# A change to a kernel

A Trainium2 kernel in raw Bass. Each change is traced through the code before it is run; then its result is given, and at the end why.

## The inputs

From the reference program:

~~~python
D_MODEL = 1024
BATCH = 1
SEQ = 256
DEPTH = 1
DEC_BATCH = 8
DEC_SEQ = 4
PAST_LEN = 2048
PAGE_SIZE = 128
A_HEADS = 8
A_HEAD_DIM = 64
A_WIDTH = A_HEADS * A_HEAD_DIM
DILATED = ((128, 1), (512, 4), (2048, 16))
WIN_MAX = max(w for w, _ in DILATED)
QB = 128
POOL_WINDOWS = (2, 4, 8, 16)
POOL_GROUPS = len(POOL_WINDOWS)
B_WIDTH = D_MODEL - A_WIDTH
POOL_GROUP_DIM = B_WIDTH // POOL_GROUPS
POOL_STATE = max(POOL_WINDOWS) - 1
MIX_IN = 3 * A_WIDTH + B_WIDTH
MIX_OUT = A_WIDTH + B_WIDTH
N_MEM = 256
X_HEADS = 4
X_HEAD_DIM = D_MODEL // X_HEADS
X_WIDTH = X_HEADS * X_HEAD_DIM
N_EXPERTS = 32
TOP_K = 4
D_FF = D_MODEL
SWIGLU_LIMIT = 7.0
SWIGLU_ALPHA = 1.702
MOE_BLOCK = 128
N_BUCKETS = 32
REL_MAX_DIST = WIN_MAX
RMS_EPS = 1e-6
NEG = -1e30
kernel_name = 'hybrid_dilated_pool_moe_decode_step'
_drawn_inputs = setup_inputs
def setup_inputs(seed: int = 0) -> dict:
    key = jax.random.key(seed)
    ks = iter(jax.random.split(key, 32))
    def nrm(shape, scale=1.0):
        return jax.random.normal(next(ks), shape, jnp.float32) * scale
    def gain(shape):
        return 1.0 + nrm(shape, 0.05)
    lb = min(WIN_MAX, PAST_LEN)
    return {
        'x_prompt': nrm((BATCH, SEQ, D_MODEL)),
        'x_sample': nrm((DEC_BATCH, DEC_SEQ, D_MODEL)),
        'cache_k_win': nrm((DEPTH, DEC_BATCH, lb, A_HEADS, A_HEAD_DIM)),
        'cache_v_win': nrm((DEPTH, DEC_BATCH, lb, A_HEADS, A_HEAD_DIM)),
        'state_pool': nrm((DEPTH, DEC_BATCH, POOL_STATE, B_WIDTH)),
        'cache_mem_k': nrm((DEPTH, DEC_BATCH, N_MEM, X_HEADS, X_HEAD_DIM)),
        'cache_mem_v': nrm((DEPTH, DEC_BATCH, N_MEM, X_HEADS, X_HEAD_DIM)),
        'mem_prompt': nrm((BATCH, N_MEM, D_MODEL)),
        'rel_bias': nrm((N_BUCKETS, A_HEADS), 0.5),
        'g_mix': gain((DEPTH, D_MODEL)),
        'w_in': nrm((DEPTH, D_MODEL, MIX_IN), D_MODEL ** -0.5),
        'w_pool': nrm((DEPTH, POOL_GROUPS, POOL_GROUP_DIM, POOL_GROUP_DIM), POOL_GROUP_DIM ** -0.5),
        'pool_scale': gain((DEPTH, B_WIDTH)),
        'w_out': nrm((DEPTH, MIX_OUT, D_MODEL), MIX_OUT ** -0.5),
        'g_mem': gain((DEPTH, D_MODEL)),
        'g_x': gain((DEPTH, D_MODEL)),
        'w_xq': nrm((DEPTH, D_MODEL, X_WIDTH), D_MODEL ** -0.5),
        'w_xk': nrm((DEPTH, D_MODEL, X_WIDTH), D_MODEL ** -0.5),
        'w_xv': nrm((DEPTH, D_MODEL, X_WIDTH), D_MODEL ** -0.5),
        'w_xo': nrm((DEPTH, X_WIDTH, D_MODEL), X_WIDTH ** -0.5),
        'g_ff': gain((DEPTH, D_MODEL)),
        'w_router': nrm((DEPTH, D_MODEL, N_EXPERTS), D_MODEL ** -0.5),
        'b_router': nrm((DEPTH, N_EXPERTS), 0.01),
        'w_gate_up': nrm((DEPTH, N_EXPERTS, D_MODEL, 2 * D_FF), D_MODEL ** -0.5),
        'b_gate_up': nrm((DEPTH, N_EXPERTS, 2 * D_FF), 0.01),
        'w_down': nrm((DEPTH, N_EXPERTS, D_FF, D_MODEL), D_FF ** -0.5),
        'b_down': nrm((DEPTH, N_EXPERTS, D_MODEL), 0.01),
        'g_final': gain((D_MODEL,)),
    }
def setup_inputs(seed=0):
    import zlib
    import numpy as np
    out = dict(_drawn_inputs(seed))
    spreads = {}
    factors = {'g_x': 3.142, 'b_gate_up': 8.0, 'b_down': 8.0}
    for name, (base, spread) in spreads.items():
        noise = np.random.default_rng([zlib.crc32(name.encode()), seed]).standard_normal(out[name].shape)
        drawn = base * np.exp(spread * noise) if base else spread * noise
        out[name] = __import__('jax').numpy.asarray(drawn.astype(out[name].dtype))
    for name, factor in factors.items():
        out[name] = (out[name] * factor).astype(out[name].dtype)
    return out
~~~

## The kernel

This version passes the check below. Parts that the changes do not touch are left out, as marked.

~~~python
import math
from contextlib import ExitStack
import concourse.bass as bass
import numpy as np
from concourse import mybir
P = 128
D = 1024
KC = D // P
SEQ, DEC_B, DEC_T = 256, 8, 4
NS = DEC_B * DEC_T
T = SEQ + NS
TOK = [(0, P), (P, P), (SEQ, NS)]
PAST = 2048
HEADS, HD = 8, 64
AW = HEADS * HD
NMEM, XH, XHD = 256, 4, 256
POOLW = (2, 4, 8, 16)
STATE = max(POOLW) - 1
EXPERTS, TOPK = 32, 4
CAP = 64
ROUNDS = -(-T // CAP)
STEPS = EXPERTS * ROUNDS
LOT = 4
NTAB = STEPS + 4
FAR = float(2 ** 20)
NEG = -1e30
EPS = 1e-6
BUCKETS = 32
TOEP = 384
def buckets(dist):
    half = BUCKETS // 2
    n = np.maximum(dist, 1).astype(np.float32)
    large = half + (np.log(n / np.float32(half)) / np.float32(math.log(PAST / half))
                    * np.float32(BUCKETS - half)).astype(np.int32)
    return np.where(dist < half, dist, np.minimum(large, BUCKETS - 1))
def bias_rows(dist, add):
    d = np.asarray(dist)
    out = np.zeros((BUCKETS + 1, d.size), np.float32)
    out[buckets(np.clip(d, 0, PAST)), np.arange(d.size)] = 1.0
    out[BUCKETS] = add
    return out
def constants():
# ... lines 43 to 52 left out
    kb, kt = np.arange(NS)[:, None] // DEC_T, np.arange(NS)[:, None] % DEC_T
    qb, qt = np.arange(NS)[None, :] // DEC_T, np.arange(NS)[None, :] % DEC_T
    fresh_mask = np.where((kb == qb) & (kt <= qt), np.where(kt == qt, math.log(3.0), 0.0), NEG)
    first = np.array([[1.0 / min(i + 1, w) for i in range(16)] for w in POOLW])
    n = np.arange(NTAB)
# ... lines 58 to 65 left out
    return {
# ... lines 67 to 70 left out
        "c_first": np.tile(first.reshape(1, 64), (P, 1)).astype(np.float32),
        "c_ident": np.eye(P, dtype=np.float32),
        "c_before": (p[:, None] < p[None, :]).astype(np.float32),
        "c_iota": np.tile(np.arange(CAP, dtype=np.float32), (P, 2)),
        "c_expert": (np.arange(96)[:, None] % 32 == n[None, :] % 32).astype(np.float32),
    }
def build(nc, i, o):
    f32, bf16, u32, i32 = mybir.dt.float32, mybir.dt.bfloat16, mybir.dt.uint32, mybir.dt.int32
    ALU, ACT, AX = mybir.AluOpType, mybir.ActivationFunctionType, mybir.AxisListType
    ds = bass.ds
    ctx = ExitStack()
    with ctx:
        def sb(name, shape, dt=f32):
            return ctx.enter_context(nc.sbuf_tensor(name, shape, dt))
        def sem(name):
            return ctx.enter_context(nc.semaphore(name))
        toep_dram = nc.dram_tensor("toep_dram", (P, HEADS, TOEP), f32, kind="Internal").ap()
# ... lines 88 to 119 left out
        UP = STATE + SEQ
# ... lines 121 to 124 left out
        US = STATE + DEC_T
# ... lines 126 to 131 left out
        before = mkTf[:, 256:384]
# ... lines 133 to 141 left out
        S_ = [small[:, 128 * s:128 * s + 96].rearrange("p (k t h) -> p k t h", k=3, t=DEC_T) for s in range(2)]
# ... lines 143 to 165 left out
        xkept = [wf[:, 12288 + 1024 * s:13312 + 1024 * s] for s in range(2)]
        logit = att[:, 4096:4192].rearrange("p (t n) -> p t n", n=EXPERTS)
        top = att[:, 4192:4216].rearrange("p (t n) -> p t n", n=8)
        idxf = att[:, 4216:4240].rearrange("p (t n) -> p t n", n=8)
        gate = sb("gate", [P, 3, TOPK])
        hot = att[:, 4240:4624].rearrange("p (t k n) -> p t k n", k=TOPK, n=EXPERTS)
        msk = att[:, 4624:4720].rearrange("p (t n) -> p t n", n=EXPERTS)
        gmat = att[:, 4720:4816].rearrange("p (t n) -> p t n", n=EXPERTS)
        posn = att[:, 4816:4912].rearrange("p (t n) -> p t n", n=EXPERTS)
        prodr = att[:, 4912:5296].rearrange("p (t k n) -> p t k n", k=TOPK, n=EXPERTS)
        gT = att[0:EXPERTS, 5336:5336 + T]
        brow = att[0:1, 5632:5664]
        cntf = att[0:1, 5664:5665]
        table = att[:, 5760:5760 + 3 * NTAB].rearrange("p (t n) -> p t n", n=NTAB)
        expert1 = att[0:96, 6260:6260 + NTAB]
        parts = att[0:96, 6912:7936].bitcast(bf16)
        braw = att[0:96, 8000:10048]
        bdn = scr[0:EXPERTS, 0:D]
        onehot = att[:, 0:384].rearrange("p (t n) -> p t n", n=2 * CAP)
        xe = [att[:, 8000 + 1024 * s:9024 + 1024 * s].rearrange("p (k n) -> p k n", n=2 * CAP) for s in range(2)]
        gc, uc, gu, sg = (att[:, 512 * s:512 * s + 512] for s in (1, 2, 3, 4))
        aT = att[:, 2560:3072].rearrange("p (j h n) -> p j h n", j=4, h=2)
        ye = att[:, 3072:3584]
        pick = att[0:96, 3776:3808].bitcast(bf16)
        gated = att[:, 3808:4192].rearrange("p (t n) -> p t n", n=2 * CAP)
        back = att[:, 4240:4240 + T]
        gfin = mvf[:, 0:D]
        taf, tbf = (a[:, :, :].rearrange("p k n -> p (k n)") for a in (ta, tb))
        xout = [taf[:, 0:D], taf[:, D:2 * D], tbf[:, 0:D]]
        TURN = 7
        bank = [ctx.enter_context(nc.psum_tensor(f"bank{b}", [P, 512], f32)) for b in range(8)]
        sx_bank = bank[7]
        jobs = []
        def add(*name):
            jobs.append(name)
        add("bias_w"), add("bias_f")
        for t in range(3):
            for h in range(2):
                add("tr1", t, h)
        for t in range(2):
            for c in range(3):
                add("qkv", t, c)
            for h in range(4):
                add("toep", 4 * t + h)
        add("qkv", 2)
        for c in range(4):
            add("u", c)
        for t in range(3):
            add("trq", t), add("trk", t)
        add("fresh", 0), add("fresh", 1)
        add("state"), add("utp"), add("uts")
        for g in range(4):
            add("pool", g)
        COPIES = [7, 1, 1, 1, 1, 1, 1, 1, 2, 5, 2, 2, 7]
        ROUND_AT = {3: 1, 6: 2}
        UNITS = [(hp, qt) for hp in range(4) for qt in range(2)]
        add("s", 0, 0), add("s", 0, 1)
        FILL = {(b, lot): [] for b in range(DEC_B) for lot in range(2)}
        for t in range(2):
            for h in range(2):
                FILL[0, t].append(("trm", t, h))
                FILL[1 + t, h].append(("mk", t, h))
                FILL[3, t].append(("trmk", t, h))
                FILL[4 + t, h].append(("mv", t, h))
        add("k8t", 0), add("qb", 0, 0), add("qb", 0, 1), add("s8", 0)
        for b in range(DEC_B):
            add("qb", b, 2), add("pt", b)
            if b >= 2:
                add("pvt", b - 2)
            for f in FILL[b, 0]:
                add(*f)
            add("qb", b, 3), add("o", b)
            if b + 1 < DEC_B:
                add("s", b + 1, 0), add("s", b + 1, 1)
            if b + 1 < DEC_B:
                add("qb", b + 1, 0), add("qb", b + 1, 1)
            if b:
                add("pv", b - 1)
            if b + 1 < DEC_B:
                add("k8t", b + 1)
            for f in FILL[b, 1]:
                add(*f)
            if b + 1 < DEC_B:
                add("s8", b + 1)
        add("pvt", DEC_B - 2), add("pv", DEC_B - 1), add("pvt", DEC_B - 1)
        add("out", 0, 0), add("out", 0, 1), add("out", 1, 0), add("out", 1, 1), add("out", 2)
        for b in range(2):
            for m in range(2):
                add("trck", b, m, 0), add("trck", b, m, 1)
        for t in range(3):
            add("tr2", t, 0), add("tr2", t, 1)
        for c in range(8):
            add("xq", c)
        for b in range(2, DEC_B):
            for m in range(2):
                add("trck", b, m, 0), add("trck", b, m, 1)
        XUNITS = [(hp, qt) for hp in range(2) for qt in range(2)]
        add("xs", 0)
        for u in range(4):
            if u + 1 < 4:
                add("xs", u + 1)
            add("xpt", u), add("xo_", u)
        add("xpts")
        for g in range(2):
            for h in range(2):
                add("pvx", g, h)
        for g in range(2):
            add("pvxt", g)
        add("xo", 0, 0), add("xo", 0, 1), add("xo", 1, 0), add("xo", 1, 1)
        add("tr3", 0, 0), add("tr3", 0, 1), add("xo", 2), add("tr3", 1, 0), add("tr3", 1, 1), add("route", 0)
        add("tr3", 2, 0), add("tr3", 2, 1), add("route", 1), add("route", 2)
        for t in range(3):
            add("pos", t)
        add("count"), add("trg")
        for t in range(3):
            add("bd", t, 0), add("bd", t, 1)
        number = {name: n for n, name in enumerate(jobs)}
        assert len(number) == len(jobs)
        bank_full = [sem(f"bank_full{b}") for b in range(TURN)]
        bank_free = [sem(f"bank_free{b}") for b in range(TURN)]
        def place(name):
            n = number[name]
            return n % TURN, n // TURN
        def take(pe, *name):
            b, use = place(name)
            if use:
                pe.wait_ge(bank_free[b], use)
            return bank[b], bank_full[b]
        def product(eng, *name):
            b, use = place(name)
            eng.wait_ge(bank_full[b], use + 1)
            return bank[b], bank_free[b]
        def read_out(eng, *name):
            b, use = place(name)
            eng.wait_ge(bank_free[b], use + 1)
        loaded = {}
        def load(eng, name, out, in_):
            eng.dma_start(out, in_).then_inc(loaded[name], 16)
        for n in ("x0", "x1", "x2", "rel", "cbias", "cfresh", "cfirst", "ident", "before", "iota", "gcol", "wr",
                  "state", "wpool", "pscale", "toep", "mem", "expert", "diag", "xdiag", "braw0", "braw1", "braw2", "brow", "bdn",
                  "gfin"):
            loaded[n] = sem(f"loaded_{n}")
        wide_in = [sem(f"wide_in{k}") for k in range(KC)]
        slim_in = [sem(f"slim_in{k}") for k in range(KC)]
        wide_used = sem("wide_used")
        slim_used = sem("slim_used")
        k_in = [sem("k_in0"), sem("k_in1")]
        v_in = sem("v_in")
        late_k, late_v = sem("late_k"), sem("late_v")
        ck_in = [sem(f"ck_in{s}") for s in range(4)]
# ... lines 316 to 357 left out
        BACK = [(0, 0), (2, None), (0, 1), (1, 0), (1, 1)]
        KEEP = PAST - DEC_T
# ... lines 360 to 365 left out
        def swap(ap):
            return ap.rearrange("p a b -> p b a")
        w_in = i["w_in"][0].rearrange("(k p) n -> k p n", p=P)
        def wch(name):
            return i[name][0].rearrange("(k p) n -> k p n", p=P)
        SLIM = ["w_xk", "w_xv", "w_out", "w_xq", "w_xo"]
        SLIM_LAST = [("mk", 1, 1), ("mv", 1, 1), ("out", 2), ("xq", 7), None]
# ... lines 373 to 390 left out
            def copy(n):
                for _ in range(n):
                    dst, src = pieces.pop(0)
                    sp.dma_start(dst, src).then_inc(stored["copies"], 16)
            def slim_round(r):
                if r:
                    b, use = place(SLIM_LAST[r - 1])
                    sp.wait_ge(bank_full[b], use + 1)
                src = wch(SLIM[r])
                for k in range(KC):
                    sp.dma_start(slim[:, k, :], src[k]).then_inc(slim_in[k], 16)
# ... lines 402 to 412 left out
            def window(dst, cache, b, s):
                src = cache[0, b]
                sp.dma_start(dst[:, 0:4, :], src[PAST - 512:PAST].rearrange("(p t) h d -> p t (h d)", p=P)).then_inc(s, 16)
                sp.dma_start(dst[:, 4:8, :], src.rearrange("(p t) h d -> p t (h d)", p=P)[:, 0:4, :]).then_inc(s, 16)
# ... lines 417 to 437 left out
            def cache_mem(dst, name, b, s):
                sp.dma_start(dst, i[name][0, b].rearrange("(m p) h d -> p m (h d)", p=P)).then_inc(s, 16)
# ... lines 440 to 475 left out
            def step0():
                sp.wait_ge(wide_used, 8)
                for k in range(KC):
                    sp.dma_start(wide[:, k, :], i["w_gate_up"][0, 0, k * P:(k + 1) * P, :]).then_inc(wide_in[k], 16)
                copy(COPIES.pop(0))
                sp.wait_ge(slim_used, 8)
                for k in range(KC):
                    sp.dma_start(slim[:, k, :], i["w_down"][0, 0, k * P:(k + 1) * P, :]).then_inc(slim_in[k], 16)
            def step(e, n):
                for k in range(KC):
                    sp.wait_ge(wide_used, 8 * n + k + 1)
                    sp.dma_start(wide[:, k, :], i["w_gate_up"][0, ds(e, 1), k * P:(k + 1) * P, :]
                                 .rearrange("e p n -> p (e n)")).then_inc(wide_in[k], 16)
                for k in range(KC):
                    sp.wait_ge(slim_used, 8 * n + k + 1)
                    sp.dma_start(slim[:, k, :], i["w_down"][0, ds(e, 1), k * P:(k + 1) * P, :]
                                 .rearrange("e p n -> p (e n)")).then_inc(slim_in[k], 16)
# ... lines 493 to 512 left out
            def link(ins):
                step[0] += 1
                ins.then_inc(pool_done, 1)
                pool.wait_ge(pool_done, step[0])
# ... lines 517 to 562 left out
        def _(act):
            A = nc.scalar.activation
            step = [0]
            def link(ins):
                step[0] += 1
                ins.then_inc(act_done, 1)
                act.wait_ge(act_done, step[0])
            def root(col, n, src, junk, wait_eps=False):
                link(A(junk, src, ACT.Square, accum_out=meansq[0:n, col:col + 1]))
                A(stat[0:n, col:col + 1], meansq[0:n, col:col + 1], ACT.Sqrt, bias=eps[0:n, :], scale=1.0 / D).then_inc(squares, 1)
# ... lines 573 to 606 left out
            act.wait_ge(toep_out, 32)
            for g in range(4):
                ps, s = product(act, "pool", g)
                A(tb[:, 4 + g, :], ps[:, 0:T], ACT.Copy, scale=pscale[:, g:g + 1]).then_inc(s, 1)
            def unit_exp(u):
                nk = P * (UNITS[u][1] + 1)
                act.wait_ge(summed, 2 * u + 2)
                for h in range(2):
                    A(lg[u % 2][:, h, 0:nk], lg[u % 2][:, h, 0:nk], ACT.Exp, bias=stat[:, 8 + 4 * (u % 2) + h:9 + 4 * (u % 2) + h],
                      accum_out=stat[:, 10 + 4 * (u % 2) + h:11 + 4 * (u % 2) + h]).then_inc(expd, 1)
            def unit_pt(u):
                w = 2 * P * (UNITS[u][1] + 1)
                ps, s = product(act, "pt", u)
                A(pT[u % 2].rearrange("p c n -> p (c n)")[:, 0:w], ps[:, 0:w], ACT.Copy).then_inc(s, 1)
            def unit_out(u):
                hp, qt = UNITS[u]
                ps, s = product(act, "o", u)
                A(tb[:, hp, P * qt:P * qt + P], ps[:, 0:P], ACT.Copy).then_inc(s, 1)
            act.wait_ge(loaded["mem"], 16)
            for t in range(2):
                root(3 + t, P, hn[:, t, :], mkTf[:, 0:D] if t == 0 else mkTf[:, D:2 * D])
            def fill(name):
                kind, t, h = name
                ps, s = product(act, *name)
                if kind == "trm":
                    for c in range(4):
                        ins = A(ta[:, 4 * h + c, P * t:P * t + P], ps[:, P * c:P * c + P], ACT.Copy,
                                scale=gcol[:, 1, 4 * h + c:4 * h + c + 1])
                    ins.then_inc(s, 1)
                elif kind == "mk":
                    A(hn[:, t, 512 * h:512 * h + 512], ps[:, :], ACT.Copy).then_inc(s, 1)
                elif kind == "trmk":
                    A(mkT[:, 4 * h:4 * h + 4, P * t:P * t + P], ps[:, :].rearrange("p (c n) -> p c n", n=P), ACT.Copy).then_inc(s, 1)
                else:
                    A(mv[:, t, 512 * h:512 * h + 512], ps[:, :], ACT.Copy).then_inc(s, 1)
            def sample_exp(b):
                act.wait_ge(shifted, b + 1)
                A(pr[:, :, :, :], pp[:, :, :, :], ACT.Exp).then_inc(sexp, 1)
            def sample_out(b):
                ps, s = product(act, "pvt", b)
                c0 = SEQ + DEC_T * b
                A(tb[:, 0:4, c0:c0 + DEC_T], ps[:, 0:16].rearrange("p (c t) -> p c t", t=DEC_T), ACT.Copy).then_inc(s, 1)
            def late_rows(win, done):
                for s in range(4):
                    ins = A(win[32 * s:32 * s + 32, 8, :], win[96:128, s, :], ACT.Copy)
                ins.then_inc(done, 1)
            def late_keys(b):
                act.wait_ge(k_in[b % 2], 32 * (b // 2 + 1))
                late_rows(kwin[b % 2], late_k)
            def late_values(b):
                act.wait_ge(v_in, 32 * (b + 1))
                late_rows(vwin, late_v)
            def late_turned(b):
                ps, s = product(act, "k8t", b)
                A(lateT, ps[:, :], ACT.Copy).then_inc(s, 1)
            late_keys(0), late_turned(0)
            unit_exp(0)
            for b in range(DEC_B):
                unit_pt(b)
                if b >= 2:
                    sample_out(b - 2)
                if b:
                    sample_exp(b - 1)
                    late_values(b - 1)
                for f in FILL[b, 0]:
                    fill(f)
                unit_out(b)
                if b + 1 < DEC_B:
                    unit_exp(b + 1)
                    late_keys(b + 1), late_turned(b + 1)
                for f in FILL[b, 1]:
                    fill(f)
            sample_out(DEC_B - 2)
            late_values(DEC_B - 1)
            sample_exp(DEC_B - 1)
            sample_out(DEC_B - 1)
            act.wait_ge(stored["mk"], 16)
            act.wait_ge(stored["pool"], 48)
            for t, (t0, n) in enumerate(TOK):
                for part in ([("out", t, 0), ("out", t, 1)] if t < 2 else [("out", 2)]):
                    read_out(act, *part)
                root(5 + t, n, x[0:n, t, :], hn[0:n, t, :])
            def keys_in(b):
                for m in range(2):
                    ps, s = product(act, "trck", b, m, 0)
                    A(ktm[b % 2][:, 0:4, P * m:P * m + P], ps[:, :].rearrange("p (c n) -> p c n", n=P), ACT.Copy).then_inc(s, 1)
            act.wait_ge(stored["kv"], 64)
            keys_in(0), keys_in(1)
            for c in range(8):
                ps, s = product(act, "xq", c)
                A(tb[:, c, :], ps[:, 0:T], ACT.Copy, scale=XHD ** -0.5).then_inc(s, 1)
            for b in range(2, DEC_B):
                act.wait_ge(xs_part, b - 1)
                keys_in(b)
            act.wait_ge(xmax_in, 1)
            A(px, sx_bank[:, 0:NMEM], ACT.Exp, bias=stat[:, 40:41], accum_out=stat[:, 41:42]).then_inc(xexp, 1)
            for u, (hp, qt) in enumerate(XUNITS):
                act.wait_ge(summed, 17 + u)
                ps, _ = product(act, "xs", u)
                for h in range(2):
                    ins = A(lg[u % 2][:, h, :], ps[:, 256 * h:256 * h + 256], ACT.Exp, bias=stat[:, 8 + 4 * (u % 2) + h:9 + 4 * (u % 2) + h],
                            accum_out=stat[:, 10 + 4 * (u % 2) + h:11 + 4 * (u % 2) + h])
                    if h == 0:
                        ins.then_inc(expd, 1)
                    else:
                        b_, _u = place(("xs", u))
                        ins.then_inc(bank_free[b_], 1)
                ps, s = product(act, "xpt", u)
                A(pT[u % 2].rearrange("p c n -> p (c n)"), ps[:, :], ACT.Copy).then_inc(s, 1)
                ps, s = product(act, "xo_", u)
                A(ta[:, 4 * hp:4 * hp + 4, P * qt:P * qt + P], ps[:, :].rearrange("p (c n) -> p c n", n=P), ACT.Copy).then_inc(s, 1)
            ps, s = product(act, "xpts")
            for m in range(2):
                ins = A(pxT[:, m, :, 0:16].rearrange("p b (h t) -> p b h t", t=DEC_T),
                        ps[:, P * m:P * m + P].rearrange("p (h b t) -> p b h t", b=DEC_B, t=DEC_T), ACT.Copy)
            ins.then_inc(s, 1)
            for g in range(2):
                ps, s = product(act, "pvxt", g)
                A(ta[:, :, SEQ + 16 * g:SEQ + 16 * g + 16], ps[:, 0:128].rearrange("p (c n) -> p c n", n=16), ACT.Copy).then_inc(s, 1)
            for t, (t0, n) in enumerate(TOK):
                for part in ([("xo", t, 0), ("xo", t, 1)] if t < 2 else [("xo", 2)]):
                    read_out(act, *part)
                root(16 + t, n, x[0:n, t, :], hn[0:n, t, :])
            act.wait_ge(toph, 1)
            for t, (t0, n) in enumerate(TOK):
                A(gate[0:n, t, :], top[0:n, t, 0:4], ACT.Exp, bias=stat[0:n, 20 + t:21 + t], accum_out=stat[0:n, 24 + t:25 + t]).then_inc(gexp, 1)
            ps, s = product(act, "trg")
            A(gT, ps[0:EXPERTS, 0:T], ACT.Copy).then_inc(s, 1)
            act.wait_ge(most_in, 1)
            crowd = act.value_load(most[0:1, 0:1], min_val=0, max_val=T)
            for name in [("bd", t, h) for t in range(3) for h in range(2)]:
                read_out(act, *name)
            act.sem_inc(y_read, 1)
            def step_(n):
                act.wait_ge(gc_in, n + 1)
                A(sg, gc, ACT.Sigmoid, scale=1.702).then_inc(sg_in, 1)
                act.wait_ge(at_full, n + 1)
                A(aT.rearrange("p j h n -> p (j h n)"), bank_t[:, :], ACT.Copy).then_inc(at_in, 1)
                act.wait_ge(back_full, n + 1)
                A(back, bank_b[:, 0:T], ACT.Copy).then_inc(back_in, 1)
                act.wait_ge(slim_used, 8 * n + 16)
                A(ye, bank_y[:, :], ACT.Copy).then_inc(y_read, 1)
# ... lines 749 to 758 left out
        def _(dve):
            V = nc.vector
            step = [0]
            def link(ins):
                step[0] += 1
                ins.then_inc(dve_done, 1)
                dve.wait_ge(dve_done, step[0])
            def inverse_root(col, n, count):
                dve.wait_ge(squares, count)
                r, v, w = stat[0:n, col:col + 1], meansq[0:n, col:col + 1], meansq[0:n, 40:41]
                V.tensor_scalar(v, v, 1.0 / D, EPS, ALU.mult, ALU.add)
                link(V.reciprocal(r, r))
                link(V.tensor_tensor(w, r, r, ALU.mult))
                link(V.tensor_tensor(w, w, v, ALU.mult))
                link(V.tensor_scalar(w, w, -0.5, 1.5, ALU.mult, ALU.add))
                link(V.tensor_tensor(r, r, w, ALU.mult))
            def norm(col, n, src, dst, count):
                inverse_root(col, n, count)
                V.tensor_scalar(dst, src, stat[0:n, col:col + 1], None, ALU.mult).then_inc(normed, 1)
            def gained(name, dst, g, tiles=(0, 1, 2)):
                for t in tiles:
                    t0, n = TOK[t]
                    for h in range(2):
                        ps, s = product(dve, name, t, h)
                        V.tensor_tensor(dst[:, 4 * h:4 * h + 4, t0:t0 + n], ps[:, :].rearrange("p (c n) -> p c n", n=P)[:, :, 0:n],
                                        gcol[:, g, 4 * h:4 * h + 4].unsqueeze(2).broadcast_to([P, 4, n]), ALU.mult).then_inc(s, 1)
# ... lines 785 to 838 left out
                V.scalar_tensor_tensor(out=dT[:, g, SEQ:T].rearrange("p (b t) -> p b t", t=DEC_T), in0=ss_[:, :, STATE:US], scalar=1.0 / w,
                                       in1=uS[:, g, :, STATE:US], op0=ALU.mult, op1=ALU.subtract)
                link(V.tensor_tensor(stat[:, 48:64], sp_[:, STATE:STATE + 16], cfirst[:, g, :], ALU.mult))
                link(V.tensor_tensor(dT[:, g, 0:16], stat[:, 48:64], uP[:, g, STATE:STATE + 16], ALU.subtract))
                dve.sem_inc(pooled, 1)
            dve.wait_ge(loaded["toep"], 16)
            def logits(u):
                hp, qt = UNITS[u]
                nk = P * (qt + 1)
                if u >= 2:
                    b_, use = place(("pt", u - 2))
                    dve.wait_ge(bank_full[b_], use + 1)
                for h in range(2):
                    ps, s = product(dve, "s", u, h)
                    V.tensor_tensor(lg[u % 2][:, h, 0:nk], ps[:, 0:nk], bias[:, 2 * hp + h, SEQ - nk:SEQ], ALU.add).then_inc(s, 1)
                for h in range(2):
                    read_out(dve, "s", u, h)
                    c = 8 + 4 * (u % 2) + h
                    V.tensor_reduce(stat[:, c:c + 1], lg[u % 2][:, h, 0:nk], AX.X, ALU.max, negate=True).then_inc(summed, 1)
            def share(u, n, nk):
                c = 10 + 4 * (u % 2)
                link(V.reciprocal(stat[:, c:c + 2], stat[:, c:c + 2]))
                V.tensor_tensor(lg[u % 2][:, :, 0:nk], lg[u % 2][:, :, 0:nk],
                                stat[:, c:c + 2].unsqueeze(2).broadcast_to([P, 2, nk]), ALU.mult).then_inc(scaled, 1)
            for g in range(4):
                b_, use = place(("pool", g))
                dve.wait_ge(bank_full[b_], use + 1)
            logits(0)
            for t in range(2):
                norm(3 + t, P, hn[:, t, :], hn[:, t, :], 4 + t)
            def shift(b):
                dve.wait_ge(gmax, b + 1)
                s = S_[b % 2]
                V.tensor_tensor(pp[:, 0:3, :, :].rearrange("p k t h -> p k (t h)"), s.rearrange("p k t h -> p k (t h)"),
                                gm.unsqueeze(1).broadcast_to([P, 3, 32]), ALU.subtract)
                link(V.tensor_tensor(pp[0:NS, 3, :, :].rearrange("p t h -> p (t h)"), bfr[:, b, :, :].rearrange("p t h -> p (t h)"),
                                     gm[0:NS, :], ALU.subtract))
                dve.sem_inc(shifted, 1)
            def sums(b):
                dve.wait_ge(sexp, b + 1)
                V.tensor_reduce(zs, pr[:, :, :, :].rearrange("p k t h -> p (t h) k"), AX.X, ALU.add).then_inc(zpart, 1)
            def shares(b):
                dve.wait_ge(zall, b + 1)
                link(V.reciprocal(zz, zz))
                V.tensor_tensor(pr[:, :, :, :].rearrange("p k t h -> p k (t h)"), pr[:, :, :, :].rearrange("p k t h -> p k (t h)"),
                                zz.unsqueeze(1).broadcast_to([P, 4, 32]), ALU.mult).then_inc(prob, 1)
            def keep(b):
                if b:
                    b_, use = place(("pvt", b - 1))
                    dve.wait_ge(bank_full[b_], use + 1)
                else:
                    dve.wait_ge(loaded["diag"], 16)
                ps, s = product(dve, "pv", b)
                V.tensor_tensor(kept, ps[:, :], own[:, 0:AW], ALU.mult).then_inc(s, 1)
            for b in range(DEC_B):
                dve.wait_ge(expd, 2 * b + 2)
                share(b, b + 1, P * (UNITS[b][1] + 1))
                dve.wait_ge(k_in[b % 2], 32 * (b // 2 + 1))
                ps, s = product(dve, "s8", b)
                V.tensor_tensor(S_[b % 2][:, 2, :, :].rearrange("p t (c h) -> p t c h", h=2), ps[:, 0:32].rearrange("p (c t h) -> p t c h", c=4, h=2),
                                bsw[:, 2, :, :].rearrange("p t (c h) -> p t c h", h=2), ALU.add).then_inc(s, 1)
                kw = kwin[b % 2]
                for t in range(DEC_T):
                    ps, s = product(dve, "qb", b, t)
                    pair = kw[:, 0:8, :].rearrange("p (k s) n -> p k s n", k=2)[:, :, t, :]
                    V.tensor_tensor(prod, pair, ps[:, :].unsqueeze(1).broadcast_to([P, 2, AW]), ALU.mult).then_inc(s, 1)
                    read_out(dve, "qb", b, t)
                    link(V.tensor_reduce(S_[b % 2][:, 0:2, t, :], prod.rearrange("p k (h d) -> p k h d", d=HD), AX.X, ALU.add))
                    if b and t < 3:
                        (shift, sums, shares)[t](b - 1)
                    if b >= 2 and t == 0:
                        keep(b - 2)
                    if t == 2 and b + 1 < DEC_B:
                        logits(b + 1)
                s = S_[b % 2]
                link(V.tensor_tensor(s[:, 0:2], s[:, 0:2], bsw[:, 0:2, :, :], ALU.add))
                link(V.tensor_reduce(mx, s.rearrange("p k t h -> p (t h) k"), AX.X, ALU.max))
                V.tensor_tensor(mx[0:NS, :], mx[0:NS, :], bfr[:, b, :, :].rearrange("p t h -> p (t h)"), ALU.max).then_inc(scored, 1)
            shift(DEC_B - 1), keep(DEC_B - 2), sums(DEC_B - 1), shares(DEC_B - 1), keep(DEC_B - 1)
            def residual(name, t):
                if t < 2 or name == "bd":
                    n = TOK[t][1]
                    for h in range(2):
                        ps, s = product(dve, name, t, h)
                        dst = x[0:n, t, 512 * h:512 * h + 512]
                        V.tensor_tensor(dst, dst, ps[0:n, :], ALU.add).then_inc(s, 1)
                    return
                ps, s = product(dve, name, 2)
                for h in range(2):
                    dst = x[0:NS, 2, 512 * h:512 * h + 512]
                    ins = V.tensor_tensor(dst, dst, ps[NS * h:NS * h + NS, :], ALU.add)
                ins.then_inc(s, 1)
            for t, (t0, n) in enumerate(TOK):
                residual("out", t)
                norm(5 + t, n, x[0:n, t, :], hn[0:n, t, :], 6 + t)
            dve.wait_ge(stored["kv"], 64)
            def keys_in(b):
                for m in range(2):
                    ps, s = product(dve, "trck", b, m, 1)
                    V.tensor_copy(ktm[b % 2][:, 4:8, P * m:P * m + P], ps[:, :].rearrange("p (c n) -> p c n", n=P)).then_inc(s, 1)
            keys_in(0), keys_in(1)
            gained("tr2", ta, 2)
            link(V.memset(qm, 0.0))
            for c in range(8):
                read_out(dve, "xq", c)
            for b in range(DEC_B):
                ins = V.tensor_copy(qm.rearrange("p (c b n) -> p c b n", c=KC, b=DEC_B)[:, :, b, DEC_T * b:DEC_T * b + DEC_T],
                                    tb[:, :, SEQ + DEC_T * b:SEQ + DEC_T * b + DEC_T])
            ins.then_inc(qm_in, 1)
            for b in range(2, DEC_B):
                dve.wait_ge(xs_part, b - 1)
                keys_in(b)
            dve.wait_ge(xs_full, 1)
            V.tensor_reduce(stat[:, 40:41], sx_bank[:, 0:NMEM], AX.X, ALU.max, negate=True).then_inc(xmax_in, 1)
            dve.wait_ge(xexp, 1)
            link(V.reciprocal(stat[:, 41:42], stat[:, 41:42]))
            V.tensor_scalar(px, px, stat[:, 41:42], None, ALU.mult).then_inc(xprob, 1)
            V.memset(pxT.rearrange("p m b n -> p (m b n)"), 0.0).then_inc(xprob, 1)
            def xmax(u):
                if u >= 2:
                    b_, use = place(("xpt", u - 2))
                    dve.wait_ge(bank_full[b_], use + 1)
                ps, _ = product(dve, "xs", u)
                c = 8 + 4 * (u % 2)
                V.tensor_reduce(stat[:, c:c + 2], ps[:, :].rearrange("p (h n) -> p h n", n=NMEM), AX.X, ALU.max, negate=True).then_inc(summed, 1)
            xmax(0)
            for u in range(4):
                if u + 1 < 4:
                    xmax(u + 1)
                read_out(dve, "xs", u)
                dve.wait_ge(expd, 17 + u)
                share(u, 9 + u, NMEM)
            dve.wait_ge(loaded["xdiag"], 16)
            for g in range(2):
                for h in range(2):
                    ps, s = product(dve, "pvx", g, h)
                    V.tensor_tensor(xkept[g][:, 512 * h:512 * h + 512], ps[:, :], xown[:, 512 * h:512 * h + 512], ALU.mult).then_inc(s, 1)
            def largest(t):
                n = TOK[t][1]
                ps, s = product(dve, "route", t)
                V.tensor_copy(logit[0:n, t, :], ps[0:n, 0:EXPERTS]).then_inc(s, 1)
                read_out(dve, "route", t)
                link(V.max(top[0:n, t, :], logit[0:n, t, :]))
                V.max_index(idx[0:n, t, :], top[0:n, t, :], logit[0:n, t, :])
                link(V.tensor_scalar(stat[0:n, 20 + t:21 + t], top[0:n, t, 0:1], -1.0, None, ALU.mult))
# ... lines 984 to 1008 left out
            def pair_onehot(n):
                for t, (t0, m) in enumerate(TOK):
                    for a in range(2):
                        ins = V.tensor_scalar(onehot[0:m, t, CAP * a:CAP * a + CAP], iota[0:m, 0:CAP], table[0:m, t, ds(n + a, 1)],
                                              None, ALU.is_equal)
                ins.then_inc(onehot_in, 2)
# ... lines 1015 to 1031 left out
            def evac_xe(half, buf):
                V.tensor_tensor(xe[buf][:, 4 * half:4 * half + 4, :], bank_x[:, :].rearrange("p (k n) -> p k n", n=2 * CAP),
                                gcol[:, 3, 4 * half:4 * half + 4].unsqueeze(2).broadcast_to([P, 4, 2 * CAP]), ALU.mult).then_inc(xe_in, 1)
# ... lines 1035 to 1103 left out
        def _(pe):
            M = nc.tensor.matmul
            TR = nc.tensor.transpose
# ... lines 1107 to 1120 left out
            def transposes(name, count, tiles=(0, 1, 2)):
                for t in tiles:
                    t0, n = TOK[t]
                    pe.wait_ge(normed, count + t)
                    for h in range(2):
                        ps, s = take(pe, name, t, h)
                        for c in range(4):
                            ins = TR(ps[:, P * c:P * c + n], hn[0:n, t, 512 * h + P * c:512 * h + P * c + P], ident[0:n, 0:n])
                        ins.then_inc(s, 1)
# ... lines 1130 to 1189 left out
            def scores(u):
                hp, qt = UNITS[u]
                nk = P * (qt + 1)
                for h in range(2):
                    ps, s = take(pe, "s", u, h)
                    r = slice(64 * h, 64 * h + 64)
                    M(ps[:, 0:nk], qT[r, hp, P * qt:P * qt + P], kT[r, hp, 0:nk], start=True, stop=True).then_inc(s, 1)
# ... lines 1197 to 1199 left out
            def turned(u):
                hp, qt = UNITS[u]
                pe.wait_ge(scaled, u + 1)
                ps, s = take(pe, "pt", u)
                for h in range(2):
                    for c in range(qt + 1):
                        z = P * ((qt + 1) * h + c)
                        ins = TR(ps[:, z:z + P], lg[u % 2][:, h, P * c:P * c + P], ident[:, :])
                ins.then_inc(s, 1)
            def unit_values(u):
                hp, qt = UNITS[u]
                read_out(pe, "pt", u)
                ps, s = take(pe, "o", u)
                for h in range(2):
                    for c in range(qt + 1):
                        hd = 64 * (2 * hp + h)
                        ins = M(ps[64 * h:64 * h + 64, 0:P], vn[:, c, hd:hd + 64], pT[u % 2][:, (qt + 1) * h + c, :], start=c == 0, stop=c == qt)
                ins.then_inc(s, 1)
            def rows_times(name, t, left, n, t0, halves=2):
                if name in ("out", "xo") and t == 2:
                    ps, s = take(pe, name, 2)
                    for k in range(KC):
# ... lines 1222 to 1232 left out
                            ins.then_inc(tk[h][1], 1)
            round_ = [1]
            def fill(name):
                kind, t, h = name
                if kind == "trm":
                    pe.wait_ge(normed, 4 + t)
                    ps, s = take(pe, *name)
                    for c in range(4):
                        ins = TR(ps[:, P * c:P * c + P], hn[:, t, 512 * h + P * c:512 * h + P * c + P], ident[:, :])
                    ins.then_inc(s, 1)
                elif kind in ("mk", "mv"):
                    if h == 0:
                        read_out(pe, "trm", t, 0), read_out(pe, "trm", t, 1)
                    ps, s = take(pe, *name)
                    for k in range(KC):
                        if t == 0 and h == 0:
                            pe.wait_ge(slim_in[k], 16 if kind == "mk" else 32)
                        ins = M(ps[:, :], ta[:, k, P * t:P * t + P], slim[:, k, 512 * h:512 * h + 512], start=k == 0, stop=k == KC - 1)
                    ins.then_inc(s, 1)
                else:
                    read_out(pe, "mk", t, h)
                    ps, s = take(pe, *name)
                    for c in range(4):
                        ins = TR(ps[:, P * c:P * c + P], hn[:, t, 512 * h + P * c:512 * h + P * c + P], ident[:, :])
                    ins.then_inc(s, 1)
            def values(b):
                pe.wait_ge(prob, b + 1)
                pe.wait_ge(v_in, 32 * (b + 1))
                pe.wait_ge(late_v, b + 1)
                ps, s = take(pe, "pv", b)
                flat = pr[:, :, :, :].rearrange("p k t h -> p k (t h)")
                for k, kind in enumerate((2, 0, 1, 3)):
                    for t in range(DEC_T):
                        g = slice(32 * t, 32 * t + 32)
                        if kind == 3:
                            ins = M(ps[g, :], flat[0:NS, 3, :], vn[0:NS, 2, :], start=False, stop=True, tile_position=(0, 32 * t))
                        else:
                            ins = M(ps[g, :], flat[:, kind, :], vwin[:, 8 if kind == 2 else 4 * kind + t, :], start=k == 0, stop=False)
                ins.then_inc(s, 1)
            def turn_values(b):
                read_out(pe, "pv", b)
                ps, s = take(pe, "pvt", b)
                for c in range(4):
                    ins = M(ps[:, 4 * c:4 * c + 4], kept[:, P * c:P * c + P], own[:, AW:AW + DEC_T], start=True, stop=True)
                ins.then_inc(s, 1)
            def row(b, t):
                ps, s = take(pe, "qb", b, t)
                r = DEC_T * b + t
                M(ps[:, :], rowsel[:, r:r + 1].broadcast_to([96, P]), qparts, start=True, stop=True).then_inc(s, 1)
            pe.wait_ge(qparts_in, 1)
            def late_turn(b):
                pe.wait_ge(late_k, b + 1)
                ps, s = take(pe, "k8t", b)
                for c in range(4):
                    ins = TR(ps[:, P * c:P * c + P], kwin[b % 2][:, 8, P * c:P * c + P], ident[:, :])
                ins.then_inc(s, 1)
            def late_scores(b):
                read_out(pe, "k8t", b)
                ps, s = take(pe, "s8", b)
                for c in range(4):
                    ins = M(ps[:, 8 * c:8 * c + 8], lateT[:, P * c:P * c + P], qpair[:, c, b].rearrange("p t h -> p (t h)"), start=True, stop=True)
                ins.then_inc(s, 1)
            late_turn(0), row(0, 0), row(0, 1), late_scores(0)
            for b in range(DEC_B):
                row(b, 2)
                turned(b)
                if b >= 2:
                    turn_values(b - 2)
                for f in FILL[b, 0]:
                    fill(f)
                row(b, 3)
                unit_values(b)
                if b + 1 < DEC_B:
                    scores(b + 1)
                if b + 1 < DEC_B:
                    row(b + 1, 0), row(b + 1, 1)
                if b:
                    values(b - 1)
                if b + 1 < DEC_B:
                    late_turn(b + 1)
                for f in FILL[b, 1]:
                    fill(f)
                if b + 1 < DEC_B:
                    late_scores(b + 1)
            turn_values(DEC_B - 2)
            values(DEC_B - 1)
            turn_values(DEC_B - 1)
            read_out(pe, "pvt", DEC_B - 1)
            round_[0] = 3
            for t, (t0, n) in enumerate(TOK):
                rows_times("out", t, tb, n, t0)
            def turn_keys(b):
                pe.wait_ge(ck_in[b % 4], 16 * (b // 4 + 1))
                for m in range(2):
                    for h in range(2):
                        ps, s = take(pe, "trck", b, m, h)
                        for c in range(4):
                            ins = TR(ps[:, P * c:P * c + P], cmem[b % 4][:, m, 512 * h + P * c:512 * h + P * c + P], ident[:, :])
                        ins.then_inc(s, 1)
            turn_keys(0), turn_keys(1)
            transposes("tr2", 6)
            for t in range(3):
                read_out(pe, "tr2", t, 0), read_out(pe, "tr2", t, 1)
            for c in range(8):
                ps, s = take(pe, "xq", c)
                for k in range(KC):
                    if c == 0:
                        pe.wait_ge(slim_in[k], 64)
                    ins = M(ps[:, 0:T], slim[:, k, P * c:P * c + P], ta[:, k, :], start=k == 0, stop=k == KC - 1)
                ins.then_inc(s, 1)
            def cross_scores(b):
                for m in range(2):
                    read_out(pe, "trck", b, m, 0), read_out(pe, "trck", b, m, 1)
                for c in range(2):
                    for h in range(XH):
                        q0 = 256 * (2 * h + c) + 32 * b
                        ins = M(sx_bank[32 * h:32 * h + 32, 0:NMEM], qm[:, q0:q0 + 32], ktm[b % 2][:, 2 * h + c, :],
                                start=b == 0 and c == 0, stop=b == DEC_B - 1 and c == 1)
                ins.then_inc(xs_full if b == DEC_B - 1 else xs_part, 1)
            pe.wait_ge(qm_in, 1)
            cross_scores(0)
            for b in range(2, DEC_B):
                turn_keys(b)
                cross_scores(b - 1)
            cross_scores(DEC_B - 1)
            def xscores(u):
                hp, qt = XUNITS[u]
                ps, s = take(pe, "xs", u)
                for h in range(2):
                    for c in range(2):
                        k = 2 * (2 * hp + h) + c
                        ins = M(ps[:, 256 * h:256 * h + 256], tb[:, k, P * qt:P * qt + P], mkT[:, k, :], start=c == 0, stop=c == 1)
                ins.then_inc(s, 1)
            xscores(0)
            for u, (hp, qt) in enumerate(XUNITS):
                if u + 1 < 4:
                    xscores(u + 1)
                pe.wait_ge(scaled, 9 + u)
                ps, s = take(pe, "xpt", u)
                for h in range(2):
                    for c in range(2):
                        z = P * (2 * h + c)
                        ins = TR(ps[:, z:z + P], lg[u % 2][:, h, P * c:P * c + P], ident[:, :])
                ins.then_inc(s, 1)
                read_out(pe, "xpt", u)
                ps, s = take(pe, "xo_", u)
                for h in range(2):
                    for c in range(2):
                        z = P * (2 * h + c)
                        hd = XHD * (2 * hp + h) + P * c
# ... lines 1383 to 1391 left out
            for g in range(2):
                tk = [take(pe, "pvx", g, h) for h in range(2)]
                for h in range(2):
                    for m in range(2):
                        for r in range(4):
                            b = 4 * g + r
                            if h == 0 and m == 0:
                                pe.wait_ge(cv_in[b], 16)
                            v = cmem[4 + b if b < 4 else b - 4]
# ... lines 1401 to 1416 left out
            def route(t):
                t0, n = TOK[t]
                read_out(pe, "tr3", t, 0), read_out(pe, "tr3", t, 1)
                ps, s = take(pe, "route", t)
                for k in range(KC):
                    M(ps[0:n, 0:EXPERTS], tb[:, k, t0:t0 + n], wr[:, k, :], start=k == 0, stop=False)
                M(ps[0:n, 0:EXPERTS], ones[0:1, 0:n], brow, start=False, stop=True).then_inc(s, 1)
# ... lines 1424 to 1446 left out
            def gather(n, half):
                for k in range(4 * half, 4 * half + 4):
                    c = 2 * CAP * (k % 4)
                    for t, (t0, m) in enumerate(TOK):
                        ins = M(bank_x[:, c:c + 2 * CAP], hn[0:m, t, P * k:P * k + P], onehot[0:m, t, :], start=t == 0, stop=t == 2)
                ins.then_inc(xg_full, 1)
# ... lines 1453 to 1487 left out
            def step_(n, i, first=False):
# ... lines 1489 to 1495 left out
                for k in range(KC):
# ... lines 1497 to 1501 left out
                    ins.then_inc(wide_used, 1)
                    if not first and k in range(1, 6):
                        give_back(n - 1, k - 1)
                pe.wait_ge(gated_in, n + 1)
# ... lines 1506 to 1537 left out
_OUTS = [
# ... lines 1539 to 1545 left out
_PLAIN = ["x_prompt", "x_sample", "cache_k_win", "cache_v_win", "state_pool", "cache_mem_k", "cache_mem_v",
          "mem_prompt", "rel_bias", "w_in", "w_pool", "w_out", "w_xq", "w_xk", "w_xv", "w_xo", "w_router",
          "b_router", "w_gate_up", "b_gate_up", "w_down", "b_down"]
def kernel(**inputs):
# ... lines 1550 to 1560 left out
    ins = {n: nc.dram_tensor(f"in_{n}", a.shape, _mybir.dt.from_np(a.dtype), kind="ExternalInput").ap() for n, a in arrays.items()}
    outs = {n: nc.dram_tensor(f"out_{n}", shape, _mybir.dt.float32, kind="ExternalOutput").ap() for n, shape in _OUTS}
# ... lines 1563 to 1566 left out
~~~

## The check

Each version is built for the chip and then run in the instruction-level simulator with its race detector on. The run must end, and the outputs must be finite and agree with the reference within bounds. A version can fail by a data race, a semaphore race, a deadlock, NaN or inf, wrong values, a read of memory that it has not written, or a refusal by the build. The simulator fills memory that was never written with NaN and refuses most reads of bytes that still belong to an earlier tile. The race detector takes semaphore waits and drains, with what follows from them, as order. Queue order serves between TensorE's matmuls and transposes, except in the row-tile case below; on another engine it does not order a compute instruction's write after an earlier compute instruction's read, whatever the distance. It also counts as data races, when nothing orders them, two engines on one PSUM bank and 32-partition quadrant, reads included; two matmuls from different row tiles of one tiling mode into one bank and quadrant; and two Pool instructions in which different Q7 cores both read or both write the same 16 partitions, the cores being counted from each operand's start partition. A wait on an engine's compute instruction covers its earlier compute instructions. Most reads of SBUF or PSUM bytes last written under another tensor's name are refused, padding included.

## Change 1, to the kernel above

~~~diff
--- before.py
+++ after.py
@@ -229,24 +229,20 @@
                 FILL[4 + t, h].append(("mv", t, h))
         add("k8t", 0), add("qb", 0, 0), add("qb", 0, 1), add("s8", 0)
         for b in range(DEC_B):
-            add("qb", b, 2), add("pt", b)
+            add("qb", b, 2), add("pt", b), add("qb", b, 3)
             if b >= 2:
                 add("pvt", b - 2)
             for f in FILL[b, 0]:
                 add(*f)
-            add("qb", b, 3), add("o", b)
+            add("o", b)
             if b + 1 < DEC_B:
-                add("s", b + 1, 0), add("s", b + 1, 1)
-            if b + 1 < DEC_B:
-                add("qb", b + 1, 0), add("qb", b + 1, 1)
+                add("k8t", b + 1), add("s", b + 1, 0), add("s", b + 1, 1), add("qb", b + 1, 0), add("qb", b + 1, 1)
             if b:
                 add("pv", b - 1)
             if b + 1 < DEC_B:
-                add("k8t", b + 1)
+                add("s8", b + 1)
             for f in FILL[b, 1]:
                 add(*f)
-            if b + 1 < DEC_B:
-                add("s8", b + 1)
         add("pvt", DEC_B - 2), add("pv", DEC_B - 1), add("pvt", DEC_B - 1)
         add("out", 0, 0), add("out", 0, 1), add("out", 1, 0), add("out", 1, 1), add("out", 2)
         for b in range(2):
@@ -670,10 +666,12 @@
                     late_values(b - 1)
                 for f in FILL[b, 0]:
                     fill(f)
+                if b + 1 < DEC_B:
+                    late_keys(b + 1)
                 unit_out(b)
                 if b + 1 < DEC_B:
+                    late_turned(b + 1)
                     unit_exp(b + 1)
-                    late_keys(b + 1), late_turned(b + 1)
                 for f in FILL[b, 1]:
                     fill(f)
             sample_out(DEC_B - 2)
@@ -902,14 +900,14 @@
                     ps, s = product(dve, "qb", b, t)
                     pair = kw[:, 0:8, :].rearrange("p (k s) n -> p k s n", k=2)[:, :, t, :]
                     V.tensor_tensor(prod, pair, ps[:, :].unsqueeze(1).broadcast_to([P, 2, AW]), ALU.mult).then_inc(s, 1)
+                    if t == 3 and b + 1 < DEC_B:
+                        logits(b + 1)
                     read_out(dve, "qb", b, t)
                     link(V.tensor_reduce(S_[b % 2][:, 0:2, t, :], prod.rearrange("p k (h d) -> p k h d", d=HD), AX.X, ALU.add))
                     if b and t < 3:
                         (shift, sums, shares)[t](b - 1)
                     if b >= 2 and t == 0:
                         keep(b - 2)
-                    if t == 2 and b + 1 < DEC_B:
-                        logits(b + 1)
                 s = S_[b % 2]
                 link(V.tensor_tensor(s[:, 0:2], s[:, 0:2], bsw[:, 0:2, :, :], ALU.add))
                 link(V.tensor_reduce(mx, s.rearrange("p k t h -> p (t h) k"), AX.X, ALU.max))
@@ -1296,24 +1294,22 @@
             for b in range(DEC_B):
                 row(b, 2)
                 turned(b)
+                row(b, 3)
                 if b >= 2:
                     turn_values(b - 2)
                 for f in FILL[b, 0]:
                     fill(f)
-                row(b, 3)
                 unit_values(b)
                 if b + 1 < DEC_B:
+                    late_turn(b + 1)
                     scores(b + 1)
-                if b + 1 < DEC_B:
                     row(b + 1, 0), row(b + 1, 1)
                 if b:
                     values(b - 1)
                 if b + 1 < DEC_B:
-                    late_turn(b + 1)
+                    late_scores(b + 1)
                 for f in FILL[b, 1]:
                     fill(f)
-                if b + 1 < DEC_B:
-                    late_scores(b + 1)
             turn_values(DEC_B - 2)
             values(DEC_B - 1)
             turn_values(DEC_B - 1)
~~~

### Trace

1. Diff, in order.
 - Job list: `qb b 3` goes right behind `pt b`. `k8t b+1` goes ahead of `s b+1`. `s8 b+1` goes ahead of `FILL[b, 1]`. The ring places (`n % TURN`) of these jobs change.
 - ACT loop: `late_keys(b + 1)` goes ahead of `unit_out(b)`, and `late_turned(b + 1)` ahead of `unit_exp(b + 1)`. Touched: `kwin[..][:, 8]`, `lateT`, `late_k`.
 - DVE loop: `logits(b + 1)` moves from the end of t=2 to between the t=3 multiply and its `read_out`. Touched: `lg`, `stat`, `summed`, `s` banks.
 - PE loop: the same reorder as the job list.

2. Does PE take jobs in list order? New list: qb2, pt, qb3, pvt(b-2), FILL0, o, k8t', s'0, s'1, qb'0, qb'1, pv(b-1), s8', FILL1. PE: `row(b, 2)`, `turned(b)`, `row(b, 3)`, `turn_values(b - 2)`, fills, `unit_values(b)`, `late_turn(b + 1)`, `scores(b + 1)`, two rows, `values(b - 1)`, `late_scores(b + 1)`, fills. The two agree for b=0 (no pvt or pv) and b=7 (no primed jobs). The prologue is unchanged, so every `place` value still names successive uses of a bank.

3. Can the 7-bank ring block? Trip b=0, relative numbers: 0 qb2, 1 pt, 2 qb3, 3-4 trm, 5 o, 6 k8t1, 7-8 s, 9-10 qb, 11 s8, 12-13 trm. Trip 1: 14 qb2, 15 pt, 16 qb3, 17 mk, 18 o, 19 k8t2, 20-21 s, 22-23 qb, 24 pv0, 25 s8, 26 mk.
 Job 16 waits for 9, `qb 1 0`, which DVE frees at its t=0 multiply. Job 17 waits for 10, freed at t=1. Job 21 (s1) waits for 14, `qb 1 2`, freed at the t=2 multiply. Job 23 waits for 16, `qb 1 3`, freed by the t=3 multiply, which now stands ahead of `logits(2)`. None needs logits first.

4. Trip 3 has two fills in each lot. Numbers: 41 qb2, 42 pt, 43 qb3, 44 pvt1, 45-46 trmk, 47 o, 48 k8t4, 49-50 s, 51-52 qb, 53 pv2, 54 s8, 55-56 trmk. Job 50, the second score block for `logits(4)`, waits for 43, `qb 3 3`. Does DVE free it before it waits for job 50? Yes: the multiply with `.then_inc(s, 1)` is issued before `logits(b + 1)`. At the old t=2 place this would have stalled; the moved line settles it.

5. Trip 4: 57 qb2 waits for 50 (freed by logits), 58 pt waits for 51 (`qb 4 0`, t=0), 59 qb3 waits for 52 (`qb 4 1`, t=1), 60 pvt2 waits for 53 (pv2, freed by `keep(2)` at t=0). Now a longer loop: DVE `sums(3)` at t=1 waits for `sexp`; ACT reaches `sample_exp(3)` only after `sample_out(2)`; that needs pvt2, and pvt2 now stands behind qb3. Job 59 needs the t=1 multiply, which precedes `sums(3)` in DVE's stream, so the chain advances.
 In trips 2, 3, 5 and 6, qb3 waits for `qb b 0`, and pvt waits for `qb b 1`: also ahead of `sums`. Trip 7: 97 qb2 waits for k8t7, 98 pt for s0, 99 qb3 for s1, 100 pvt5 for `qb 7 0`, 101 o for `qb 7 1`, 102 pv6 for pv5. The tail (pvt6, pv7, pvt7) waits for s8(7), qb2(7), pt(7). All are freed by work that needs no later job.

6. ACT against DVE: `unit_exp(b + 1)` waits `summed >= 2u + 2`, raised in logits. `late_turned(b + 1)` now precedes it and needs k8t', which in trip 3 waits for `qb 3 2`. DVE gets there through `sums` and `shares`, needing `sample_exp(2)`, earlier in the ACT stream. FILL1 evacuations follow `unit_exp`; the next pt on PE follows the fills and needs `scaled`, which needs `unit_exp`, already ahead. No cycle among these engines.

7. `late_keys(b + 1)` waits `k_in[(b+1) % 2] >= 32 * ((b+1) // 2 + 1)`. PE now runs `late_turn(b + 1)` before `values(b - 1)`. If SP loaded the value window of b, waiting on pv(b-1), ahead of the key window b+1, this would close a cycle. SP's window loop is left out. DVE finishes with the key slot of b-1 at `qb b-1 3`, earlier than PE issues pv(b-1), so keys first is possible; the question stays partly unseen.

8. `kwin[..][:, 8]`: ACT writes it for b+1 after PE's `late_turn(b - 1)` read. `late_turned(b - 1)` already waited on that job's `bank_full`, earlier in ACT's stream. PE's read of the new rows waits `late_k >= b + 2`.

9. `lateT` has one buffer. ACT overwrites it for b+1 while PE's `late_scores(b)` may still read? ACT waits for `k8t b+1`, which PE issues after `late_scores(b)`; a wait on an engine's compute instruction covers its earlier compute instructions. `late_scores(b + 1)` has its own `read_out(pe, "k8t", b)`, called with b+1, ahead of the read.

10. `prod` and `lg` on DVE: logits stands between the write of `prod` and its reduce, and touches only `lg`, `stat`, `bias` and `s` banks. The Trainium skill's VectorE page says that DRAIN does not make a same-engine read-after-write safe; `read_out(dve, "qb", b, t)` still stands before the reduce, waiting on the multiply's own increment. `lg[(b+1) % 2]` was read by `turned(b - 1)`; `dve.wait_ge(bank_full[b_], use + 1)` on `pt b-1` covers that. Its reduce is guarded by `read_out(dve, "s", u, h)`. The `stat` columns were last read by ACT's exp of unit b-1, and `share(b - 1)` waited on `expd`.

11. `pr`, `kept`, `pT`: `sample_exp(b)` in trip b+1 follows `sample_out(b - 1)`, whose pvt comes after pv(b-1) on PE. `keep(b - 1)` waits on pvt(b-2) full. `unit_pt(b)` reuses the slot of unit b-2, whose `o` ACT evacuated. These orders survive.

12. PSUM: each job has its bank exclusively between `take` and the free increment, so two engines never meet there. Shapes and operands are unchanged, with no added buffer.

13. Weighing: the printed ring, waits and buffers close. The riskiest access is `late_rows` into `kwin[..][:, 8]` ahead of `unit_out`, closed by the earlier `product(act, "k8t", b)` wait and by `late_k` for the reader. The residual risk is a deadlock through SP's unseen window order. The forecast is that the version passes.

Verdict before the run: it passes the check (chance of passing: 82 in 100).

### Result

The version passed the check.

## Why change 1 passed

A near version deadlocked:

~~~text
DeadlockException: Deadlock detected!
simulate(): machine quiescent with 37 timeline(s) still parked — deadlock:
  core 0 I-129: parked on SemWait { wait: SyncWait { sync_type: semaphore, id: 103, ant_name: Some("bank_full3"), wait_mode: sem_ge_imm, wait_value: Some(15), wait_reg: None }, receive_overhead_ns: 0 }
  core 0 I-1564: parked on SemWait { wait: SyncWait { sync_type: semaphore, id: 100, ant_name: Some("bank_full0"), wait_mode: sem_ge_imm, wait_value: Some(15), wait_reg: None }, receive_overhead_ns: 7 }
[cut]
~~~

From that version to this one:

~~~diff
--- before.py
+++ after.py
@@ -901,4 +901,6 @@
                     pair = kw[:, 0:8, :].rearrange("p (k s) n -> p k s n", k=2)[:, :, t, :]
                     V.tensor_tensor(prod, pair, ps[:, :].unsqueeze(1).broadcast_to([P, 2, AW]), ALU.mult).then_inc(s, 1)
+                    if t == 3 and b + 1 < DEC_B:
+                        logits(b + 1)
                     read_out(dve, "qb", b, t)
                     link(V.tensor_reduce(S_[b % 2][:, 0:2, t, :], prod.rearrange("p k (h d) -> p k h d", d=HD), AX.X, ALU.add))
@@ -907,6 +909,4 @@
                     if b >= 2 and t == 0:
                         keep(b - 2)
-                    if t == 2 and b + 1 < DEC_B:
-                        logits(b + 1)
                 s = S_[b % 2]
                 link(V.tensor_tensor(s[:, 0:2], s[:, 0:2], bsw[:, 0:2, :, :], ALU.add))
~~~

The place most likely to break is the seven-bank ring, where PE's `take` may wait on a bank that DVE frees later in its own stream. Counted from the first job, trip 0 begins at job 48. In trip 3 `qb 3 3` is job 91 and `s 4 1` is job 98, and both fall on bank 0. PE can therefore fill `s 4 1` only after DVE's t=3 multiply has incremented `bank_free0`. The passing version issues that multiply and then calls `logits(b + 1)` under `if t == 3 and b + 1 < DEC_B`.

The near version called `logits(b + 1)` at the end of t=2. DVE then waited for `s 4 1` ahead of the multiply that frees its bank. `use + 1` for job 98 is 14 + 1, which is the message's `bank_full0` at 15, parked as I-1564. `bank_full3` at 15 is job 101, `pv 2`, queued on PE behind the blocked job; I-129 is likely a wait for it on another queue.

In the kernel before the change, `qb 3 3` came after the fills and `k8t 4` after the score jobs, so `s 4 1` reused the bank of `pt 3`, which ACT frees. The rule comes from the code: `n % TURN` in `place` and the wait in `take`.

On a chip. No chip run of this version is shown, and a pass in the simulator leaves that open.

The trace in hindsight. The forecast was right. Step 4 decided it: it found that `s 4 1` reuses the bank of `qb 3 3`, and its remark "At the old t=2 place this would have stalled" is what the near version's run shows.

Step 6 is false in "DVE gets there through `sums` and `shares`". `qb 3 2` is freed by the t=2 multiply, which follows `shift(2)` and `sums(2)`; `shares(2)` comes after it. The conclusion of that step holds.

Step 7 left the order of SP's key and value window loads open because those lines are left out. The pass settles that this order closes no cycle in the simulator.

To carry over. When jobs on a rotating bank ring are reordered, recount for each trip which job held the bank seven places earlier. Then check that the engine freeing it does so before its own wait on the new job.
